# A change to a kernel

A Trainium2 kernel in raw Bass. Each change is traced through the code before it is run; then its result is given, and at the end why.

## The inputs

From the reference program:

~~~python
D_MODEL = 1024
BATCH = 1
SEQ = 256
DEPTH = 2
HEAD_DIM = 64
RET_DIM = D_MODEL // 4
RET_HEADS = RET_DIM // HEAD_DIM
RET_CHUNK = 128
SSD_DIM = D_MODEL // 2
SSD_HEADS = SSD_DIM // HEAD_DIM
SSD_GROUPS = 2
SSD_STATE = 64
SSD_CONV = 4
SSD_CHUNK = 128
SSD_CONV_DIM = SSD_DIM + 2 * SSD_GROUPS * SSD_STATE
SWA_DIM = D_MODEL // 4
SWA_HEADS = SWA_DIM // HEAD_DIM
SWA_KV_HEADS = 2
SWA_KV_DIM = SWA_KV_HEADS * HEAD_DIM
WINDOW = 128
REL_BUCKETS = 32
REL_MAX_DIST = WINDOW
MIX_DIM = RET_DIM + SSD_DIM + SWA_DIM
IN_SIZES = (RET_DIM, RET_DIM, RET_DIM, RET_DIM,
            SSD_DIM, SSD_CONV_DIM, SSD_HEADS,
            SWA_DIM, SWA_KV_DIM, SWA_KV_DIM)
IN_DIM = sum(IN_SIZES)
D_FF = 2816
N_EXPERTS = 8
TOP_K = 2
D_FF_EXPERT = 3584
N_DENSE = (DEPTH + 1) // 2
N_MOE = DEPTH // 2
DEEPNORM_ALPHA = (2 * DEPTH) ** 0.25
DEEPNORM_BETA = (8 * DEPTH) ** -0.25
LN_EPS = 1e-5
CHUNK = 64
N_MEM = 256
MLSTM_HEADS = 4
MLSTM_WIDTH = D_MODEL
QKV_BLOCK = 4
MLSTM_CONV = 4
def setup_inputs(seed=0):
    out = dict(first_inputs(seed))
    for name, value in second_inputs(seed + 1).items():
        if name != "x":
            out[name + "_2"] = value
    return out
def setup_inputs(seed=0):
    import zlib
    import numpy as np
    out = dict(_drawn_inputs(seed))
    spreads = {}
    factors = {'conv_b': 3.517,
     'ssd_norm_w': 2.783,
     'sinks': 7.304,
     'router_b': 4.965,
     'ml_conv_b_2': 3.308,
     'ml_norm_g_2': 6.043,
     'ml_skip_2': 8.0,
     'cv_ln_g_2': 4.883,
     'cv_ln_b_2': 5.718,
     'cv_b_pw_2': 3.518,
     'norm_x_2': 8.0,
     'norm_mem_2': 8.0,
     'norm_ffn_2': 2.706,
     'ffn_b_up_2': 2.691,
     'ffn_dw_b_2': 2.776,
     'final_norm_2': 2.786}
    for name, (base, spread) in spreads.items():
        noise = np.random.default_rng([zlib.crc32(name.encode()), seed]).standard_normal(out[name].shape)
        drawn = base * np.exp(spread * noise) if base else spread * noise
        out[name] = __import__('jax').numpy.asarray(drawn.astype(out[name].dtype))
    for name, factor in factors.items():
        out[name] = (out[name] * factor).astype(out[name].dtype)
    return out
~~~

## The kernel

This version passes the check below. Parts that the changes do not touch are left out, as marked.

~~~python
import math
import numpy as np
import concourse.bass as bass
from concourse import mybir
from contextlib import ExitStack
F32 = mybir.dt.float32
F32R = mybir.dt.float32r
I32 = mybir.dt.int32
ACT = mybir.ActivationFunctionType
ALU = mybir.AluOpType
AX = mybir.AxisListType.X
AP = bass.AP
D = 1024
S = 256
# ... lines 15 to 21 left out
NRAW = 4
NH = 3
USZ = 2048
ARENA = 16680
C_ID, C_INV, C_ONE, C_TRI, C_NEG, C_SW = 0, 128, 160, 288, 416, 672
C_DEC, C_BD, C_LOW, C_IOT, C_HOT = 800, 1824, 1856, 1920, 2048
# ... lines 28 to 56 left out
def param_rows(A):
    two = lambda nm: (nm + "0", nm + "1")
    rows = [(("c",), 8, A["c"].rearrange("a (r q) -> (a r) q", q=128))]
# ... lines 60 to 76 left out
def u_tm(w, k0, k1, key):
    return [(key, w[128 * k:128 * (k + 2), :].rearrange("(c p) n -> p c n", p=128)) for k in range(k0, k1, 2)]
def u_blk(w, n0, n1, key, kc=4):
    return [(key, w[128 * k:128 * (k + kc), n0:n1].rearrange("(c p) n -> p c n", p=128)) for k in range(0, 8, kc)]
N_PAIRS = 11
# ... lines 82 to 94 left out
def u_moe(wg, wu, wd):
    out = []
    for n in range(7 * NEXP + 1):
# ... lines 98 to 100 left out
        if n > 0:
            x, b = (n - 1) // 7, (n - 1) % 7
            out += u_tm(wd[x], 4 * b, 4 * b + 4, f"moe{x}d")
    return out
EARLY_KEYS = ((0, 1), (0, 2), (0, 3), (1, 2), (1, 3))
def stream_plan(A, mem):
# ... lines 107 to 110 left out
    for l in range(2):
        w = A["w_in"][l]
        out += u_fm(w, 2304, 2312, f"in{l}dt") + u_fm(w, 1536, 2304, f"in{l}x") + u_fm(w, 2312, 2568, f"in{l}q")
# ... lines 114 to 120 stand in the diff
            out += [("mf", mem)] + early(0)
            out += u_moe(A["expert_w_gate"][0], A["expert_w_up"][0], A["expert_w_down"][0])
    for l in range(2):
# ... lines 124 to 148 left out
        self.sem, self.unit, self.n, self.total, self.at = sem, unit, 0, 0, {}
    def up(self, *step):
        self.n += self.unit
        self.total = max(self.total, self.n)
        if step:
            assert self.at.setdefault(step, self.n) == self.n, step
        return self.sem, self.unit
    def __call__(self, *step):
        return self.sem, self.at[step] if counted[0] else 1
    def last(self):
        return self.sem, self.n
# ... lines 160 to 167 left out
def view(ap, *dims):
    return AP(ap.tensor, ap.offset, [list(ap.ap[0])] + [list(d) for d in dims])
# ... lines 170 to 172 left out
def emit_program(nc, ctx, A, out):
    signals = []
    def sig(name, unit=1):
        signals.append(Signal(ctx.enter_context(nc.semaphore(name)), unit))
        return signals[-1]
    def sb(name, shape, dt=F32):
        return ctx.enter_context(nc.sbuf_tensor(name, shape, dt))
    RAW = sb("RAW", [128, NRAW, USZ])
# ... lines 181 to 183 left out
    X2H, X2L = sb("X2H", [128, 8, 256], F32R), sb("X2L", [128, 8, 256], F32R)
    X = sb("X", [128, 2, D])
    CST = sb("CST", [128, C_HOT])
    PC = sb("PC", [128, 12 * 128])
    AR = sb("AR", [128, ARENA])
    MOD = sb("MOD", [128, 2, 48])
# ... lines 190 to 192 left out
    PS = ctx.enter_context(nc.psum_tensor("PS", [128, 8, 512], F32))
    ident = CST[:, C_ID:C_ID + 128]
    ones = CST[:, C_ONE:C_ONE + 128]
# ... lines 196 to 199 left out
    def ar(off, *shape):
        n = int(np.prod(shape))
        assert off + n <= ARENA, (off, shape)
        a = AR[:, off:off + n]
        if len(shape) == 2:
            a = a.rearrange("p (a b) -> p a b", a=shape[0])
        if len(shape) == 3:
            a = a.rearrange("p (a b c) -> p a b c", a=shape[0], b=shape[1])
        return a
# ... lines 209 to 226 left out
    SMT = sm(256)
    HSC, HSH = sm(8), sm(8)
# ... lines 229 to 236 left out
    ada_in = [sig(f"ada{i}", 16) for i in range(6)]
    hi, lo, used = sig("hi"), sig("lo"), sig("used")
    pe_fm, act_fm, dve_fm, act_ev, pe_tm = sig("pe_fm"), sig("act_fm"), sig("dve_fm"), sig("act_ev"), sig("pe_tm")
    pe_front, act_front, dve_front = sig("pe_front"), sig("act_front"), sig("dve_front")
    pe_ada, dve_ada = sig("pe_ada"), sig("dve_ada")
    pe_mix, act_mix, dve_mix, pool_mix = sig("pe_mix"), sig("act_mix"), sig("dve_mix"), sig("pool_mix")
    pe_res, act_res, dve_res = sig("pe_res"), sig("act_res"), sig("dve_res")
# ... lines 244 to 249 left out
    rows = param_rows(A)
# ... lines 251 to 256 left out
    for names, r, src in rows:
# ... lines 258 to 275 left out
    def pcol(name, i=0):
        o = pc_at[name] + i
        return PC[:, o:o + 1]
    def pcols(name, n, i=0):
        o = pc_at[name] + i
        return PC[:, o:o + n]
# ... lines 282 to 285 left out
    CH = {}
# ... lines 287 to 292 left out
    moe_first, moe_last = CH["moe0g"][0], CH["moe7d"][-1]
    ring, slot_of, before, held = [0, 1], [], [], {}
# ... lines 295 to 337 left out
    def split_hi(a):
        n = cursor["hi"]
        cursor["hi"] += 1
        if n < len(halved):
            i = halved[n]
            a.wait_ge(*raw[slot_of[i]](i))
            if n >= NH:
                a.wait_ge(*used(halved[n - NH]))
            a.activation(HI[:, n % NH, 0:size(i)], raw_at(i), ACT.Copy).then_inc(*hi.up(i))
    def split_lo(v):
        m = cursor["lo"]
        cursor["lo"] += 1
        if m < len(halved):
            i = halved[m]
            n = size(i)
            v.wait_ge(*hi(i))
            v.tensor_tensor(LO[:, m % NH, 0:n], raw_at(i), HI[:, m % NH, 0:n].bitcast(F32), ALU.subtract).then_inc(
                *lo.up(i))
# ... lines 356 to 366 left out
    def mm_down(t, i, LH, LL, banks, first, last, finished=None):
        h, l = hi_of(i), lo_of(i)
        def piece(c, tt, nb):
            ts, ns = slice(128 * tt, 128 * tt + 128), slice(512 * nb, 512 * nb + 512)
            return mm3(t, PS[:, banks[2 * tt + nb], :], LH(c)[:, ts], LL(c)[:, ts], h[:, c, ns], l[:, c, ns],
                       first and c == 0, last and c == 1)
        if last:
            for q in range(4):
                piece(0, q // 2, q % 2)
                z = piece(1, q // 2, q % 2)
                if q < 3:
                    z.then_inc(*pe_tm.up(finished, q))
        else:
            for c in range(2):
                for q in range(4):
                    z = piece(c, q // 2, q % 2)
        return z
    def mm_down_pair(t, pair, LH, LL, banks, finished):
        for q in range(4):
            ts, ns = slice(128 * (q // 2), 128 * (q // 2) + 128), slice(512 * (q % 2), 512 * (q % 2) + 512)
            for n, i in enumerate(pair):
                for c in range(2):
                    z = mm3(t, PS[:, banks[q], :], LH(n, c)[:, ts], LL(n, c)[:, ts], hi_of(i)[:, c, ns], lo_of(i)[:, c, ns],
                            False, n + c == 2)
                if n == 0 and q == 3:
                    z.then_inc(*used.up(i))
            if q < 3:
                z.then_inc(*pe_tm.up(finished, q))
        return z
# ... lines 396 to 413 left out
    def pe_gemm_tm(t, key, H, L, banks, ready, between=None):
        for j, i in enumerate(CH[key]):
            if between:
                between(j)
                if j == 3:
                    break
            t.wait_ge(*lo(i))
            t.wait_ge(*ready(j))
            if between and j == 2:
                t.wait_ge(*lo(CH[key][3]))
                t.wait_ge(*ready(3))
                mm_down_pair(t, CH[key][2:], lambda n, c: H[:, 4 + 2 * n + c, :], lambda n, c: L[:, 4 + 2 * n + c, :], banks,
                             key).then_inc(*used.up(CH[key][3]))
            else:
                mm_down(t, i, lambda c: H[:, 2 * j + c, :], lambda c: L[:, 2 * j + c, :], banks, j == 0, j == 3,
                        key).then_inc(*used.up(i))
# ... lines 430 to 439 left out
    def turn(t, parts):
        for d, s_ in parts:
            n = s_.shape[0]
            z = t.transpose(d, s_, ident[0:n, 0:n])
        return z
    XF = ar(0, 8, 256)
    def pe_to_fm(t, tag, src, banks, half=None, order=(0, 1, 2, 3), ready=None):
        for n, cp in enumerate(order):
            b = banks[cp % len(banks)]
            if n >= len(banks):
                t.wait_ge(*dve_fm(tag, "lo", order[n - len(banks)]))
            if half and cp % 2 == 0:
                t.wait_ge(*half(cp // 2))
            if ready:
                t.wait_ge(*ready(cp))
            turn(t, [(PS[:, b, 256 * ci + 128 * tt:256 * ci + 128 * tt + 128],
                      src[:, tt, 128 * (2 * cp + ci):128 * (2 * cp + ci) + 128])
                     for ci in range(2) for tt in range(2)]).then_inc(*pe_fm.up(tag, cp))
    def fm_bank(banks, cp, ci):
        return PS[:, banks[cp % len(banks)], 256 * ci:256 * ci + 256]
    def act_fm_scaled(a, tag, banks, H, scale, order=(0, 1, 2, 3)):
        for cp in order:
            a.wait_ge(*pe_fm(tag, cp))
            for ci in range(2):
                c = 2 * cp + ci
                z = a.activation(H[:, c, :], fm_bank(banks, cp, ci), ACT.Copy, scale=1.0 if scale(c) is None else scale(c))
            z.then_inc(*act_fm.up(tag, cp))
    def dve_fm_scaled(v, tag, banks, H, L, scale, order=(0, 1, 2, 3)):
        for cp in order:
            v.wait_ge(*act_fm(tag, cp))
            for ci in range(2):
                c = 2 * cp + ci
                h = H[:, c, :].bitcast(F32)
                if scale(c) is None:
                    z = v.tensor_tensor(L[:, c, :], fm_bank(banks, cp, ci), h, ALU.subtract)
                else:
                    z = v.scalar_tensor_tensor(L[:, c, :], fm_bank(banks, cp, ci), scale(c), h, ALU.mult, ALU.subtract)
            z.then_inc(*dve_fm.up(tag, "lo", cp))
    def act_fm_biased(a, tag, banks, func, scale, bias, cols=XF):
        for cp in range(4):
# ... lines 480 to 484 left out
    def dve_fm_biased(v, tag, H, L, cols=XF):
        for cp in range(4):
# ... lines 487 to 493 left out
        for cp in range(4):
# ... lines 495 to 504 left out
    def act_softplus(a, sa, sv, tmps, *step, between=None):
        x, tt, u, w, z = tmps
# ... lines 507 to 509 left out
        a.activation(tt, tt, ACT.Exp, scale=-1.0).then_inc(*sa.up(*step, "exp"))
# ... lines 511 to 514 left out
    def dve_softplus(v, sa, sv, dst, src, sign, tmps, *step, between=(None, None)):
        x, tt, u, w, z = tmps
# ... lines 517 to 522 left out
        if between[1]:
            between[1]()
        v.wait_ge(*sa(*step, "ln"))
# ... lines 526 to 532 left out
        v.tensor_tensor(w, w, tt, ALU.mult).then_inc(*sv.up())
        v.wait_ge(*sv.last())
        v.tensor_tensor(w, w, u, ALU.mult).then_inc(*sv.up())
        v.tensor_tensor(z, z, tt, ALU.mult).then_inc(*sv.up())
        v.wait_ge(*sv.last())
# ... lines 538 to 580 stand in the diff
            if q > 1:
                t.wait_ge(*dve_ada("sum", 0, q - 2))
            turn(t, [(PS[:, b, 128 * j:128 * j + 128], acc[:, 512 * q + 128 * j:512 * q + 128 * j + 128])
                     for j in range(4)]).then_inc(*pe_ada.up("turn", 0, q))
    def dve_ada_first(v, bank):
        for q in range(4):
            v.wait_ge(*pe_ada("turn", 0, q))
            v.tensor_reduce(MOD[:, 0, 4 * q:4 * q + 4], PS[:, bank + q % 2, :].rearrange("p (a n) -> p a n", a=4), AX,
                            ALU.add).then_inc(*dve_ada.up("sum", 0, q))
        v.wait_ge(*dve_ada.last())
# ... lines 591 to 608 stand in the diff
        z.then_inc(*dve_ada.up("mod", n))
    def sp_front(s):
        s.dma_start(CST[:, 0:C_ONE], A["cst"][:, 0:C_ONE]).then_inc(*cst0.up())
        for m in range(8):
            ada_load(s, m)
# ... lines 614 to 618 left out
    def pe_front_program(t):
        t.wait_ge(*cst0.all())
        t.wait_ge(*par0.all())
        turn(t, [(PS[:, 0, 0:128], PR[:, 0, :])]).then_inc(*pe_front.up("param", 0))
# ... lines 623 to 643 left out
        for tile, dst, src in row_dmas:
# ... lines 645 to 648 left out
        for src, n in ((A["dt_bias"], 16), (A["a_log"], 16), (A["d_skip"], 16), (A["sinks"], 8), (A["router_b"], 8),
                       (A["ml_b_gate_2"], 16)):
            a.dma_start(SROW[:, o:o + n], AP(src.tensor, src.offset, [[n, 1], [1, n]])).then_inc(*small.up())
            o += n
        for tile, dst, src in row_dmas:
# ... lines 654 to 675 left out
        a.activation(COS, ang, ACT.Sin, scale=0.5).then_inc(*act_front.up("cos"))
# ... lines 677 to 720 left out
    def act_late_params(a, n):
        if n == 0:
            a.wait_ge(*dve_fm(("f", 0), "lo", 3))
            a.dma_start(WR[:, :, :], A["router_w"][0].rearrange("(c p) n -> p c n", p=128)).then_inc(*misc.up())
        for dst, src in late_dmas[n::7]:
            a.dma_start(dst, src).then_inc(*par_late.up())
    def pe_late_params(t, g):
        if g == 0:
            t.wait_ge(*par_late.all())
        if g == 2:
            t.wait_ge(*act_front("late", 0))
        turn(t, [(PS[:, 2 + g % 2, 128 * (i - 4 * g):128 * (i - 4 * g) + r], PR2(i)[0:r, :])
                 for i in range(4 * g, min(4 * g + 4, 10)) for r in (min(128, late_n - 128 * i),)]).then_inc(
            *pe_front.up("late", g))
    def act_late_columns(a, parts):
        for g in parts:
# ... lines 737 to 757 stand in the diff
    def sp_gains(s, l, j):
        for q, nm in enumerate(("ln_g", "ln_b")):
            s.dma_start((LG2, LB2)[q] if l + j == 2 else LNR[:, q, :], AP(A[nm].tensor, A[nm].offset + (2 * l + j) * D, [[0, 128], [1, D]])).then_inc(
                *gains.up(l, j, q))
    def act_residual(a, l, j):
        act_rows(a, (l, j), GB)
    def dve_residual(v, l, j, key, between):
        v.wait_ge(*act_res("rows", (l, j), 1))
        for k in range(2):
            for nb in range(2):
                ns, q = slice(512 * nb, 512 * nb + 512), 2 * k + nb
                v.wait_ge(*bank_done(key, q))
                v.tensor_tensor(TT[:, k, ns], PS[:, 4 + q, :], GB[:, ns], ALU.mult).then_inc(*dve_res.up())
                v.wait_ge(*dve_res.last())
# ... lines 772 to 790 left out
    def dve_combine(v, l, j):
        nl, sc, sh = ((0, 32, 24), (1, 8, 0), (1, 32, 24))[2 * l + j]
        v.tensor_tensor(HSC, pcols(f"ln_g{l}{j}", 8), MOD[:, nl, sc:sc + 8], ALU.mult)
        v.tensor_tensor(HSH, pcols(f"ln_b{l}{j}", 8), MOD[:, nl, sc:sc + 8], ALU.mult).then_inc(*dve_res.up())
        v.wait_ge(*dve_res.last())
        v.tensor_tensor(HSH, HSH, MOD[:, nl, sh:sh + 8], ALU.add).then_inc(*dve_res.up("combined", l, j))
    R = ar(6144, 2, 1024)
# ... lines 798 to 810 left out
    O8, O8s = ar(15650, 8, 64), ar(16162, 8, 64)
# ... lines 812 to 814 left out
    mx, ng, den, ek = [SMT[:, 128 + 8 * i:136 + 8 * i] for i in range(4)]
    def halves(a):
        return a.rearrange("p (t h) -> p t h", t=2)
    def pe_mixer1(t, l):
# ... lines 819 to 822 left out
        ready = lambda q: dve_fm(("h", l), "lo", q)
        rows = lambda j, k: pe_gemm_blk(t, f"in{l}r{j}", k, X1H, X1L, [0, 1], ready)
# ... lines 825 to 942 left out
        for h in range(4):
            rv = lambda k: R[:, k, 512 + 64 * h:512 + 64 * h + 64]
# ... lines 945 to 947 left out
        z.then_inc(*pe_mix.up("inner", l))
        t.wait_ge(*act_mix("pt", l, 3))
        for h in range(4):
            av = lambda k: AVD[:, k, 64 * (h // 2):64 * (h // 2) + 64]
            t.matmul(PS[:, 7, 64 * h:64 * h + 64], PT1[:, h, 0:128], av(0), start=True, stop=True)
# ... lines 953 to 962 stand in the diff
                z = t.matmul(o, E8[:, h, 128 * k:128 * k + 128], xv(0), start=True, stop=(k == 0))
# ... lines 964 to 987 stand in the diff
            a.wait_ge(*used(CH[f"in{l}r{j}"][1]))
            for k in range(2):
                a.activation(dst[:, k, :], PS[:, k, :], fn).then_inc(*act_ev.up(f"in{l}r{j}", k))
        def ev_x(j):
            a.wait_ge(*used(CH[f"in{l}x"][j]))
            a.activation(XP[:, 2 * j:2 * j + 2, 3:259], PS[:, 4 + j % 2, :].rearrange("p (c n) -> p c n", c=2),
                         ACT.Copy).then_inc(*act_ev.up(f"in{l}x", j))
            split_hi(a)
        def silu_x(j):
            a.wait_ge(*dve_mix("conv", l, j))
            a.activation(XC1[:, 2 * j:2 * j + 2, :], XC1[:, 2 * j:2 * j + 2, :], ACT.Silu).then_inc(*act_mix.up("xc", l, j))
        def ev_xs(c):
            a.wait_ge(*pe_mix("xs", l, c))
# ... lines 1001 to 1062 left out
        for cp in range(2):
# ... lines 1064 to 1070 left out
        for h in range(4):
            a.activation(LG[:, h, 0:128], LG[:, h, 0:128], ACT.Exp, bias=ng[:, h:h + 1], accum_out=den[:, h:h + 1])
            z = a.activation(LG[:, h, 128:384], LG[:, h, 128:384], ACT.Exp, bias=ng[:, 4 + h:5 + h],
                             accum_out=den[:, 4 + h:5 + h])
        z.then_inc(*act_mix.up("probs", l))
# ... lines 1076 to 1081 left out
        probs(2)
        probs(3)
        a.activation(R[:, :, 768:1024], R[:, :, 768:1024], ACT.Silu).then_inc(*act_mix.up("rg", l))
# ... lines 1085 to 1107 stand in the diff
        def ada():
            if l == 0:
                ada_step(v, 8 + side[0])
                ada_step(v, 9 + side[0])
                side[0] += 2
        def conv(j):
            v.wait_ge(*act_ev(f"in{l}x", j))
            for k in range(4):
                for c in (2 * j, 2 * j + 1):
                    if k == 0:
                        z = v.tensor_scalar(XC1[:, c, :], XP[:, c, 0:256], pcol(f"conv_w{l}", c), pcol(f"conv_b{l}", c),
                                            ALU.mult, ALU.add)
                    else:
                        z = v.scalar_tensor_tensor(XC1[:, c, :], XP[:, c, k:k + 256], pcol(f"conv_w{l}", 6 * k + c),
# ... lines 1122 to 1145 left out
        def gate(g):
# ... lines 1147 to 1176 left out
        dve_softplus(v, act_mix, dve_mix, DTt, DTt, 1.0, (T8, U8, CS, CSN, AA), "dt", l,
                     between=(before_exp, lambda: conv(0)))
# ... lines 1179 to 1233 left out
        v.reciprocal(den, den).then_inc(*dve_mix.up("den", l))
# ... lines 1235 to 1238 left out
        if l == 0:
            dve_ada_sum(v, 1, 3)
        ada()
        v.wait_ge(*act_mix("xs", l, 3))
        v.tensor_tensor(XD.rearrange("p t (h d) -> p t h d", h=8), XS.rearrange("p t (h d) -> p t h d", h=8),
                        view(DTt, [8, 2], [1, 8], [0, 64]), ALU.mult).then_inc(*dve_mix.up("xd", l))
        h8 = lambda a: a.rearrange("p t (h d) -> p t h d", h=8)
        v.wait_ge(*dve_mix("xd", l))
# ... lines 1247 to 1257 stand in the diff
        v.wait_ge(*dve_mix.last())
        v.tensor_scalar(m8, m8, 1.0 / 64, None, ALU.mult).then_inc(*dve_mix.up())
        v.wait_ge(*dve_mix.last())
        v.tensor_tensor(O8, po, every8(m8), ALU.subtract).then_inc(*dve_mix.up())
        v.wait_ge(*dve_mix.last())
        v.tensor_tensor(O8s, O8, O8, ALU.mult).then_inc(*dve_mix.up())
        v.wait_ge(*dve_mix.last())
# ... lines 1265 to 1321 stand in the diff
        split_lo(v)
    RH3 = X2H[:, :, :].rearrange("p a b -> p (a b)").rearrange("p (s c n) -> p s c n", s=4, c=2)
    RL3 = X2L[:, :, :].rearrange("p a b -> p (a b)").rearrange("p (s c n) -> p s c n", s=4, c=2)
    SG = ar(6144, 2, 512)
    HF = ar(7168, 2, 512)
    PD = ar(4096, 2, 4, 258)
    CV = ar(6160, 2, 4, 256)
    def pe_ffn(t, key, tag, free_g, free_u, done, before_end, paired=False):
        n = 0
        for p in range(N_PAIRS + 1):
            if p < N_PAIRS:
                for half, nm in ((0, "g"), (1, "u")):
                    i, b = CH[key + nm][p], (p % 2) * 2 + half
                    t.wait_ge(*lo(i))
# ... lines 1336 to 1346 left out
            if p == N_PAIRS and paired:
                before_end()
                pair = CH[key + "d"][N_PAIRS - 2:]
# ... lines 1350 to 1355 left out
            for q in downs(p) if p < N_PAIRS or not paired else ():
                i = CH[key + "d"][q]
                t.wait_ge(*lo(i))
                t.wait_ge(*dve_ffn(key, "lo", q))
                if q == N_PAIRS - 1:
                    before_end()
                mm_down(t, i, lambda c: RH3[:, q % 3, c, :], lambda c: RL3[:, q % 3, c, :], [4, 5, 6, 7], q == 0,
                        q == N_PAIRS - 1, key + "d").then_inc(*used.up(i))
                done(n, p)
                n += 1
    def act_hidden(a, key, p, src):
        a.wait_ge(*dve_ffn(key, "hid", p))
        if p > 2:
            a.wait_ge(*used(CH[key + "d"][p - 3]))
        a.activation(RH3[:, p % 3].rearrange("p c n -> p (c n)"), src, ACT.Copy).then_inc(*act_ffn.up(key, "hi", p))
    def dve_hidden(v, key, p, src):
        v.wait_ge(*act_ffn(key, "hi", p))
# ... lines 1373 to 1380 stand in the diff
        s.wait_ge(*dve_ada("step", len(ADA) - 1))
        for k in range(2):
# ... lines 1383 to 1388 left out
    def pe_memory(t):
        t.wait_ge(*dve_two("normed", 1, "mem"))
        t.wait_ge(*act_res("rows", (0, 1), 1))
        for cp in range(4):
# ... lines 1393 to 1398 left out
        for cp in range(4):
# ... lines 1400 to 1428 left out
    def act_early_out(a, n):
        a.wait_ge(*act_ev("ek", n))
# ... lines 1431 to 1440 left out
    def pe_ffn1(t):
        def done(n, p):
# ... lines 1443 to 1454 stand in the diff
    def act_ffn1(a):
        a.wait_ge(*dve_res("combined", 0, 0))
        act_fm_biased(a, ("f", 0), [2, 3], ACT.Identity, lambda c: HSC[:, c:c + 1], lambda c: HSH[:, c:c + 1])
        split_hi(a)
        for p in range(N_PAIRS):
# ... lines 1460 to 1462 left out
            a.wait_ge(*used(CH["ffng"][p]))
# ... lines 1464 to 1479 left out
    def dve_ffn1(v):
        def done(n, p):
# ... lines 1482 to 1489 stand in the diff
            v.tensor_tensor(HF[:, p % 2, :], SG[:, p % 2, :], PS[:, (p % 2) * 2 + 1, :], ALU.mult).then_inc(
                *dve_ffn.up("ffn", "hid", p))
# ... lines 1492 to 1497 left out
        for p in range(1, N_PAIRS - 1):
# ... lines 1499 to 1501 left out
            if p < N_PAIRS - 2:
                done(3 * p + 1, p)
            if p in (1, 2):
# ... lines 1505 to 1511 stand in the diff
        split_lo(v)
        dve_memory(v)
# ... lines 1514 to 1521 left out
    GB2, LG2, LB2 = ar(14080, 1024), ar(15104, 1024), CST[:, C_DEC:C_DEC + 1024]
    CMP, CM2 = ar(9984, 2, 8, 8), ar(10112, 2, 8, 8)
    SCR, SHR = ar(12032, 1024), ar(13056, 1024)
# ... lines 1525 to 1533 left out
        for cp in range(4):
# ... lines 1535 to 1552 left out
    def act_router(a):
        a.wait_ge(*dve_res("combined", 1, 0))
        for cp in range(4):
            a.wait_ge(*pe_moe("xf", cp))
            for ci in range(2):
                c = 2 * cp + ci
                z = a.activation(XF[:, c, :], PS[:, cp, 256 * ci:256 * ci + 256], ACT.Identity, bias=HSH[:, c:c + 1],
                                 scale=HSC[:, c:c + 1])
# ... lines 1561 to 1573 left out
        for cp in (1, 3):
# ... lines 1575 to 1980 left out
    VF = ar(15624, 4, 256)
    QF, KF = ar(4336, 8, 256), ar(12552, 8, 256)
# ... lines 1983 to 2027 left out
    def fm_places(l):
        order = [(f"in2{l}m", j) for j in range(4)]
# ... lines 2030 to 2036 left out
    def pe_layer2(t, l):
        ready = lambda tag: lambda q: dve_fm((tag, l), "lo", q)
# ... lines 2039 to 2072 left out
        def gates(j, part, first, last):
            for k in range(2):
                for n, c in enumerate(part):
                    src = (QF, KF, VF)[j]
# ... lines 2077 to 2091 left out
        for cp in range(2):
# ... lines 2093 to 2099 left out
        for cp in range(2, 4):
# ... lines 2101 to 2106 left out
        for cp in range(2):
            product(0, cp, XC, 0, act_two("qkv", 2, cp + 2, l))
        chunk(f"in2{l}a", 3, X1H, X1L)
        for cp in range(2, 4):
# ... lines 2111 to 2113 left out
        for cp in range(4):
# ... lines 2115 to 2192 left out
        for cp in range(4):
# ... lines 2194 to 2248 left out
    def act_layer2(a, l):
        places = fm_places(l)
        def ev_bias(key, j, dst, func, name, off, pad=0):
# ... lines 2252 to 2277 left out
        def first_taps(j):
            a.wait_ge(*dve_two("glu", j, l))
            for c in (2 * j, 2 * j + 1):
                z = a.activation(UC[:, c, :], UP[:, c, 0:256], ACT.Identity, bias=pcol(f"cv_dw_b{l}", c),
                                 scale=pcol(f"cv_dw_w{l}", c))
# ... lines 2283 to 2294 left out
        for j in range(4):
            ev_bias(f"in2{l}m", j, XM, ACT.Identity, f"b_in{l}", 0, 3)
            a.wait_ge(*act_ev(f"in2{l}m", j))
            for c in (2 * j, 2 * j + 1):
                z = a.activation(XC[:, c, :], XM[:, c, 0:256], ACT.Identity, bias=pcol(f"ml_conv_b{l}", c),
                                 scale=pcol(f"ml_conv_w{l}", c))
# ... lines 2301 to 2328 left out
        for cp in range(4):
# ... lines 2330 to 2378 left out
        for cp in range(4):
# ... lines 2380 to 2390 left out
        for _ in range(3):
# ... lines 2392 to 2414 left out
        for _ in range(3):
# ... lines 2416 to 2445 left out
    def dve_layer2(v, l):
# ... lines 2447 to 2506 left out
        dve_softplus(v, act_two, dve_two, SPF, GA, -1.0, soft, "soft", l,
                     between=(lambda: conv_taps(5), lambda: conv_taps(3)))
# ... lines 2509 to 2575 left out
        for cp in range(4):
# ... lines 2577 to 2645 left out
        for _ in range(3):
# ... lines 2647 to 2651 left out
        for _ in range(4):
# ... lines 2653 to 2680 left out
        for _ in range(3):
# ... lines 2682 to 2688 left out
        for p in range(N_PAIRS):
            for q in range(2):
                v.wait_ge(*act_ffn(key, "pad", p, q))
                for ci in range(2):
                    c = 22 * q + 2 * p + ci
                    s_, dst = PD[:, p % 2, 2 * q + ci, :], CV[:, p % 2, 2 * q + ci, :]
# ... lines 2695 to 2771 left out
    def pool_residual(g, l, j):
        for k in range(2):
            g.wait_ge(*dve_res("var", l, j, k))
            pool_rsqrt(g, RS[:, k:k + 1], MV[:, k, 1:2], LN_EPS, "res", l, j, k)
    def gpsimd_program(g):
# ... lines 2777 to 2779 left out
        for l in range(2):
            g.wait_ge(*dve_fm(("h", l), "lo", 3))
# ... lines 2782 to 2788 stand in the diff
                pool_rms(g, "mem", dst=RSM)
                pool_residual(g, 0, 1)
    def gpsimd_program2(g):
        pool_last_norm(g)
        for l in range(2):
            pool_rms(g, "mix", l)
            g.wait_ge(*dve_fm(("n1", l), "lo", 3))
# ... lines 2796 to 2798 left out
            pool_rsqrt(g, R8s, view(MV8[:, 1:2], [2, 8]), LN_EPS, "heads", l)
# ... lines 2800 to 2802 left out
            pool_rms(g, "ffn", l)
            g.wait_ge(*dve_fm(("nf", l), "lo", 3))
# ... lines 2805 to 2815 stand in the diff
                    sp_memory_cols(s, l, pe_two("scores", 3, l))
                if i == CH[f"mld{l}"][2]:
                    sp_early_keys(s, l)
            if i == CH["ek"][3]:
                sp_memory_cols(s, "next", used(CH["xv0"][3]))
            n = i - CH["ffng"][0] - 8
# ... lines 2822 to 2829 stand in the diff
            if i == CH["ffng"][0] + 33:
                sp_memory(s)
# ... lines 2832 to 2838 left out
            for k in SIDE_AFTER.get(i, ()):
                ada_load(s, 8 + 2 * k)
                ada_load(s, 9 + 2 * k)
# ... lines 2842 to 2901 left out
def kernel(**inputs):
# ... lines 2903 to 2905 left out
    arrays, A = {}, {}
    for name in _INS:
        a = np.ascontiguousarray(inputs[name])
        arrays[f"in_{name}_dram"] = a
        A[name] = nc.dram_tensor(f"in_{name}_dram", a.shape, mybir.dt.from_np(a.dtype), kind="ExternalInput").ap()
    a = constants()
    arrays["in_cst_dram"] = a
    A["cst"] = nc.dram_tensor("in_cst_dram", a.shape, mybir.dt.float32, kind="ExternalInput").ap()
# ... lines 2914 to 2917 left out
~~~

## The check

Each version is built for the chip and then run in the instruction-level simulator with its race detector on. The run must end, and the outputs must be finite and agree with the reference within bounds. A version can fail by a data race, a semaphore race, a deadlock, NaN or inf, wrong values, a read of memory that it has not written, or a refusal by the build. The simulator fills memory that was never written with NaN and refuses most reads of bytes that still belong to an earlier tile.

## Change 1, to the kernel above

~~~diff
--- before.py
+++ after.py
@@ -114,7 +114,7 @@
         out += u_fm(w, 2568, 2696, f"in{l}k") + u_fm(w, 2696, 2824, f"in{l}v")
         for j in range(3):
             out += u_blk(w, 512 * j, 512 * j + 512, f"in{l}r{j}")
-        out += u_tm(A["w_out"][l], 0, 8, f"out{l}")
+        out += u_tm(A["w_out"][l], 6, 8, f"out{l}") + u_tm(A["w_out"][l], 0, 6, f"out{l}")
         if l == 0:
             out += u_ffn(A["ffn_w_gate"][0], A["ffn_w_up"][0], A["ffn_w_down"][0], 0, "ffn")
         else:
@@ -538,43 +538,63 @@
         v.tensor_tensor(w, w, z, ALU.add).then_inc(*sv.up())
         v.wait_ge(*sv.last())
         v.scalar_tensor_tensor(dst, x, 0.0, w, ALU.max, ALU.add).then_inc(*sv.up(*step))
-    ADA, ADA_OF = [], []
-    for blocks, cols, slots, accs in (([(0, 0)], 2048, [ar(8192 + 2048 * i, 2048) for i in range(4)], [ar(2304, 2048)]),
-                                      ([(0, 1), (0, 2)], 1024, [RAW[:, 2, 0:1024], RAW[:, 2, 1024:2048]], [RAW[:, 3, :]]),
-                                      ([(1, 0), (1, 1), (1, 2)], 2048, [ar(8192, 2048), ar(10240, 2048)],
-                                       [ar(12288, 2048), ar(14336, 2048)])):
-        m0 = len(ADA)
-        for n, (l, b) in enumerate(blocks):
+    ADA, ADA_OF, ADA_SUM = [], {}, ((0, 0, 16), (0, 16, 16), (0, 32, 8), (1, 0, 16), (1, 16, 16), (1, 32, 16), (0, 40, 8))
+    STAGE = ([ar(8192 + 2048 * i, 2048) for i in range(4)], [RAW[:, 2, 0:1024], RAW[:, 2, 1024:2048]],
+             [ar(8192, 2048), ar(10240, 2048)])
+    SUMMED = (ar(2304, 2048), RAW[:, 3, :], RAW[:, 3, 0:1024], ar(12288, 2048), ar(14336, 2048), ar(12288, 2048),
+              ar(5120, 1024))
+    SAME_SUM = {2: 1, 5: 3}
+    def ada_plan():
+        last, stage_m = {}, [[], [], []]
+        def step(n, stage, parts):
+            m, slots = len(ADA), STAGE[stage]
+            k = len(stage_m[stage])
+            ADA.append((n, parts, (0, 4, 0)[stage] + k % len(slots), slots[k % len(slots)],
+                        stage_m[stage][k - len(slots)] if k >= len(slots) else None, last.get((n, parts[0][1]))))
+            stage_m[stage].append(m)
+            last[n, parts[0][1]] = ADA_OF[n] = m
+        for k in range(8):
+            step(0, 0, ((k, 0, 2048),))
+        for k in range(8):
+            for c0 in (0, 1024):
+                step(1, 1, ((k, c0, 1024),))
+        for k in range(8):
+            step(2, 1, ((k, 0, 1024),))
+        for n in (3, 4, 5):
             for k in range(8):
-                for c0 in range(0, 2048, cols):
-                    m = len(ADA) - m0
-                    ADA.append((l, b, k, c0, cols, (4 if cols < 2048 else 0) + m % len(slots), slots[m % len(slots)], accs[n % len(accs)],
-                                len(ADA) - len(slots) if m >= len(slots) else None,
-                                len(ADA_OF) - len(accs) if n >= len(accs) else None))
-            ADA_OF.append(len(ADA) - 1)
-    ADA1 = ADA_OF[2] + 1
+                step(n, 2, ((k, 0, 2048),))
+            for k in ((0,), (2,), (4, 6))[n - 3]:
+                step(6, 2, ((k, 0, 1024), (k + 1, 0, 1024)))
+    ada_plan()
+    ADA1 = 32
     def ada_load(s, m):
-        l, b, k, c0, cols, sl, slot, acc, prev, _ = ADA[m]
+        n, parts, sl, slot, prev, _ = ADA[m]
+        l, q, _ = ADA_SUM[n]
+        k, c0, cols = parts[0]
         if prev is not None:
             s.wait_ge(*dve_ada("step", prev))
         elif m == ADA1:
             s.wait_ge(*dve_res("z", 0, 0, 1))
-        o = 2048 * b + c0
-        s.dma_start(slot, A["w_ada"][l][128 * k:128 * k + 128, o:o + cols]).then_inc(*ada_in[sl].up(m))
+        o, r = 128 * q + c0, 128 * len(parts)
+        s.dma_start(slot.rearrange("p (c n) -> p c n", n=cols) if len(parts) > 1 else slot,
+                    A["w_ada"][l][128 * k:128 * k + r, o:o + cols].rearrange("(c p) n -> p c n", p=128) if len(parts) > 1
+                    else A["w_ada"][l][128 * k:128 * k + r, o:o + cols]).then_inc(*ada_in[sl].up(m))
     def ada_step(v, m):
-        l, b, k, c0, cols, sl, slot, acc, _, acc_user = ADA[m]
+        n, parts, sl, slot, _, before_ = ADA[m]
         v.wait_ge(*ada_in[sl](m))
-        o = acc[:, c0:c0 + cols]
-        if k == 0:
-            if acc_user is not None:
-                v.wait_ge(*pe_ada("sum", acc_user))
-            v.wait_ge(*act_front("param", 0))
-            v.tensor_scalar(o, slot, pcol("c", 0), None, ALU.mult).then_inc(*dve_ada.up("step", m))
-        else:
-            v.wait_ge(*dve_ada("step", m - (2 if cols < 2048 else 1)))
-            v.scalar_tensor_tensor(o, slot, pcol("c", k), o, ALU.mult, ALU.add).then_inc(*dve_ada.up("step", m))
+        for i, (k, c0, cols) in enumerate(parts):
+            o, src = SUMMED[n][:, c0:c0 + cols], slot[:, cols * i:cols * i + cols]
+            if k == 0:
+                if n in SAME_SUM:
+                    v.wait_ge(*pe_ada("sum", SAME_SUM[n]))
+                v.wait_ge(*act_front("param", 0))
+                z = v.tensor_scalar(o, src, pcol("c", 0), None, ALU.mult)
+            else:
+                v.wait_ge(*(dve_ada.last() if i else dve_ada("step", before_)))
+                z = v.scalar_tensor_tensor(o, src, pcol("c", k), o, ALU.mult, ALU.add)
+            z.then_inc(*(dve_ada.up("step", m) if i + 1 == len(parts) else dve_ada.up()))
     def pe_ada_first(t, bank):
-        acc = ADA[ADA_OF[0]][7]
+        acc = SUMMED[0]
         t.wait_ge(*dve_ada("step", ADA_OF[0]))
         for q in range(4):
             b = bank + q % 2
@@ -591,18 +611,18 @@
         v.tensor_tensor(MOD[:, 0, 0:16], MOD[:, 0, 0:16], pcols("b_ada0", 16, 0), ALU.add).then_inc(*dve_ada.up())
         v.wait_ge(*dve_ada.last())
         v.tensor_scalar(MOD[:, 0, 8:16], MOD[:, 0, 8:16], 1.0, None, ALU.add).then_inc(*dve_ada.up("mod", 0))
-    def pe_ada_sum(t, n, bank):
-        acc = ADA[ADA_OF[n]][7]
+    def pe_ada_sum(t, n, bank, at=0):
         t.wait_ge(*dve_ada("step", ADA_OF[n]))
-        for j in range(16):
-            z = t.matmul(PS[:, bank, j:j + 1], acc[:, 128 * j:128 * j + 128], ones[:, 0:1], start=True, stop=True)
+        for j in range(ADA_SUM[n][2]):
+            z = t.matmul(PS[:, bank, at + j:at + j + 1], SUMMED[n][:, 128 * j:128 * j + 128], ones[:, 0:1], start=True,
+                         stop=True)
         z.then_inc(*pe_ada.up("sum", n))
-    def dve_ada_sum(v, n, bank):
-        l, b = ADA[ADA_OF[n]][0:2]
+    def dve_ada_sum(v, n, bank, at=0):
+        l, q0, r = ADA_SUM[n]
         v.wait_ge(*pe_ada("sum", n))
-        z = v.tensor_tensor(MOD[:, l, 16 * b:16 * b + 16], PS[:, bank, 0:16], pcols(f"b_ada{l}", 16, 16 * b), ALU.add)
+        z = v.tensor_tensor(MOD[:, l, q0:q0 + r], PS[:, bank, at:at + r], pcols(f"b_ada{l}", r, q0), ALU.add)
         for q in (8, 16, 32, 40):
-            if 16 * b <= q < 16 * b + 16:
+            if q0 <= q < q0 + r:
                 z.then_inc(*dve_ada.up())
                 v.wait_ge(*dve_ada.last())
                 z = v.tensor_scalar(MOD[:, l, q:q + 8], MOD[:, l, q:q + 8], 1.0, None, ALU.add)
@@ -737,21 +757,14 @@
             o, n = late_at + 512 * g, min(512, late_n - 512 * g)
             a.wait_ge(*pe_front("late", g))
             a.activation(PC[:, o:o + n], PS[:, 2 + g % 2, 0:n], ACT.Copy).then_inc(*act_front.up("late", g))
-    DG = ar(5120, 8, 128)
-    def dve_diag(v, tag, cols):
-        for c in range(8):
-            z = v.tensor_scalar(DG[:, c, :], ident, cols[:, c:c + 1], None, ALU.mult)
-        z.then_inc(*dve_res.up("diag", tag))
-    def pe_rows(t, tag):
-        t.wait_ge(*dve_res("diag", tag))
+    def pe_rows(t, tag, cols, bank=0):
         for h in range(2):
-            for c in range(4):
-                z = t.matmul(PS[:, h, 128 * c:128 * c + 128], ones, DG[:, 4 * h + c, :], start=True, stop=True)
-            z.then_inc(*pe_res.up("rows", tag, h))
-    def act_rows(a, tag, dst):
+            turn(t, [(PS[:, bank + h, 128 * c:128 * c + 128], view(cols[:, 4 * h + c:4 * h + c + 1], [0, 128]))
+                     for c in range(4)]).then_inc(*pe_res.up("rows", tag, h))
+    def act_rows(a, tag, dst, bank=0):
         for h in range(2):
             a.wait_ge(*pe_res("rows", tag, h))
-            a.activation(dst[:, 512 * h:512 * h + 512], PS[:, h, :], ACT.Copy).then_inc(*act_res.up("rows", tag, h))
+            a.activation(dst[:, 512 * h:512 * h + 512], PS[:, bank + h, :], ACT.Copy).then_inc(*act_res.up("rows", tag, h))
     LNR = ar(2048, 2, 1024)
     GB = ar(4096, 1024)
     TT = ar(0, 2, 1024)
@@ -953,10 +966,12 @@
             t.matmul(PS[:, 7, 256 + 64 * h:256 + 64 * h + 64], PT1[:, h, 128:256], av(0), start=True, stop=False)
             z = t.matmul(PS[:, 7, 256 + 64 * h:256 + 64 * h + 64], PT1[:, h, 256:384], av(1), start=False, stop=True)
         z.then_inc(*pe_mix.up("pv", l))
-        t.wait_ge(*act_ev(f"in{l}r2", 1))
-        pe_rows(t, (l, 0))
-        t.wait_ge(*dve_mix("gate", l, 1))
-        for k in range(2):
+        def turn_mix(cp):
+            t.wait_ge(*dve_mix(("swa", "retout", "ssd", "ssd")[cp], l))
+            turn(t, [(PS[:, MIX_BANKS[cp], 256 * ci + 128 * tt:256 * ci + 128 * tt + 128],
+                      R[:, tt, 128 * (2 * cp + ci):128 * (2 * cp + ci) + 128])
+                     for ci in range(2) for tt in range(2)]).then_inc(*pe_fm.up(("mix", l), cp))
+        def y(k):
             for h in range(8):
                 xv = lambda j: XD[:, j, 64 * h:64 * h + 64]
                 o = PS[:, 4 + k, 64 * h:64 * h + 64]
@@ -964,24 +979,47 @@
                 if k:
                     z = t.matmul(o, E8[:, h, 256:384], xv(1), start=False, stop=True)
             z.then_inc(*pe_mix.up("y", l, k))
+        def out_rows(n):
+            i = CH[f"out{l}"][n]
+            t.wait_ge(*lo(i))
+            t.wait_ge(*dve_fm(("mix", l), "lo", n))
+            mm_down(t, i, lambda c: X2H[:, 2 * n + c, :], lambda c: X2L[:, 2 * n + c, :], [4, 5, 6, 7], n == 0,
+                    False).then_inc(*used.up(i))
+        t.wait_ge(*act_ev(f"in{l}r2", 1))
+        t.wait_ge(*dve_ada("mod", 4 if l else 1))
+        pe_rows(t, (l, 0), MOD[:, l, 16:24])
+        t.wait_ge(*dve_mix("gate", l, 1))
+        y(0)
+        turn_mix(0)
+        y(1)
+        turn_mix(1)
+        t.wait_ge(*dve_mix("gated", l, 1))
+        t.wait_ge(*act_mix("qt", l, 1))
+        out_rows(0)
         t.wait_ge(*act_res("rows", (l, 0), 1))
-        pe_to_fm(t, ("mix", l), R, [2, 3, 0, 1], order=MIXED,
-                 ready=lambda cp: dve_mix("retout", l) if cp == 0 else dve_mix("swa", l) if cp == 3 else dve_mix("ssd", l))
-        def between(j):
-            if l == 1 and j == 1:
-                t.wait_ge(*dve_fm(("mix", 1), "lo", 3))
-                pe_rows(t, "scale")
-            if l == 1 and j == 2:
-                t.wait_ge(*act_res("rows", "scale", 1))
-                pe_rows(t, "shift")
-            if l == 1 and j == 3:
-                t.wait_ge(*act_res("rows", "shift", 1))
-                pe_rows(t, "gate")
-        pe_gemm_tm(t, f"out{l}", X2H, X2L, [4, 5, 6, 7], lambda j: dve_fm(("mix", l), "lo", j), between)
-        if l == 0:
-            pe_ada_sum(t, 2, 1)
+        turn_mix(2)
+        turn_mix(3)
+        if l == 1:
+            t.wait_ge(*dve_fm(("mix", 1), "lo", 1))
+            t.wait_ge(*dve_res("combined", 1, 0))
+            pe_rows(t, "scale", HSC, 2)
+        out_rows(1)
+        if l == 1:
+            t.wait_ge(*dve_fm(("mix", 1), "lo", 3))
+            pe_rows(t, "shift", HSH)
+            t.wait_ge(*act_res("rows", "scale", 1))
+            t.wait_ge(*dve_ada("mod", 5))
+            pe_rows(t, "gate", MOD[:, 1, 40:48], 2)
+        else:
+            pe_ada_sum(t, 2, 2)
+        pair = CH[f"out{l}"][2:]
+        for n in range(2):
+            t.wait_ge(*lo(pair[n]))
+            t.wait_ge(*dve_fm(("mix", l), "lo", 2 + n))
+        mm_down_pair(t, pair, lambda n, c: X2H[:, 4 + 2 * n + c, :], lambda n, c: X2L[:, 4 + 2 * n + c, :], [4, 5, 6, 7],
+                     f"out{l}").then_inc(*used.up(pair[1]))
     SQR = ar(10770, 2, 512)
-    MIXED = (0, 3, 1, 2)
+    MIX_BANKS = (2, 3, 0, 1)
     LGB = (6, 3, 7, 2)
     def act_mixer1(a, l):
         def rows(j, dst, fn):
@@ -1085,23 +1123,29 @@
         rows(2, SZ, ACT.Silu)
         act_residual(a, l, 0)
         split_hi(a)
-        for k in range(2):
+        def squares(k):
             a.wait_ge(*dve_mix("gated", l, k))
             for g in range(2):
                 z = a.activation(SQR[:, k, 256 * g:256 * g + 256], XS[:, k, 256 * g:256 * g + 256], ACT.Square,
                                  scale=1.0 / 16, accum_out=m4[:, 2 * k + g:2 * k + g + 1])
-        z.then_inc(*act_mix.up("ssdvar", l))
-        act_fm_scaled(a, ("mix", l), [2, 3, 0, 1], X2H, lambda c: pcol(f"ssd_norm{l}", c - 2) if 2 <= c < 6 else None, MIXED)
+            z.then_inc(*act_mix.up("ssdvar", l, k))
+        mixed = lambda *cps: act_fm_scaled(a, ("mix", l), MIX_BANKS, X2H, lambda c: pcol(f"ssd_norm{l}", c - 4) if c > 3 else None,
+                                           cps)
+        mixed(0)
+        squares(0)
+        mixed(1)
+        squares(1)
+        mixed(2, 3)
+        if l == 1:
+            act_rows(a, "scale", SCR, 2)
         split_hi(a)
         if l == 1:
-            act_rows(a, "scale", SCR)
             act_memory_cols(a, "router", 0, raw[slot_of[CH["mf"][0]]](CH["mf"][0]), raw_cols(CH["mf"][0]))
+            act_rows(a, "shift", SHR)
+            act_rows(a, "gate", GB2, 2)
+        split_hi(a)
         split_hi(a)
         if l == 1:
-            act_rows(a, "shift", SHR)
-        split_hi(a)
-        if l == 1:
-            act_rows(a, "gate", GB2)
             act_small(a)
     def dve_mixer1(v, l):
         side = [0]
@@ -1247,11 +1291,10 @@
         v.tensor_tensor(h8(XS), h8(XS), view(dsk[:, l, :], [0, 2], [1, 8], [0, 64]), ALU.mult).then_inc(*dve_mix.up("skip", l))
         ada()
         split_lo(v)
+        if l == 1:
+            dve_combine(v, 1, 0)
         gate(0)
         gate(1)
-        v.wait_ge(*pe_mix("pt", l, 3))
-        dve_diag(v, (l, 0), MOD[:, l, 16:24])
-        ada()
         v.wait_ge(*pe_mix("inner", l))
         po = PS[:, 6, :].rearrange("p (a b) -> p a b", a=8)
         v.tensor_reduce(m8, po, AX, ALU.add).then_inc(*dve_mix.up())
@@ -1265,57 +1308,45 @@
         v.tensor_reduce(v8, O8s, AX, ALU.add).then_inc(*dve_mix.up())
         v.wait_ge(*dve_mix.last())
         v.tensor_scalar(v8, v8, 1.0 / 64, None, ALU.mult).then_inc(*dve_mix.up("retvar", l))
-        v.wait_ge(*dve_mix("skip", l))
-        for k in range(2):
+        def gated(k):
             v.wait_ge(*pe_mix("y", l, k))
             v.tensor_tensor(XS[:, k, :], PS[:, 4 + k, :], XS[:, k, :], ALU.add).then_inc(*dve_mix.up())
             v.wait_ge(*act_ev(f"in{l}r2", k))
             v.wait_ge(*dve_mix.last())
             v.tensor_tensor(XS[:, k, :], XS[:, k, :], SZ[:, k, :], ALU.mult).then_inc(*dve_mix.up("gated", l, k))
-        v.wait_ge(*act_mix("rg", l))
+        mixed = lambda *cps: dve_fm_scaled(v, ("mix", l), MIX_BANKS, X2H, X2L,
+                                           lambda c: pcol(f"ssd_norm{l}", c - 4) if c > 3 else None, cps)
         v.wait_ge(*pe_mix("pv", l))
         v.wait_ge(*dve_mix("den", l))
-        R4 = R[:, :, 768:1024].rearrange("p t (h d) -> p t h d", h=4)
+        v.tensor_tensor(R[:, :, 0:256].rearrange("p t (h d) -> p t h d", h=4),
+                        PS[:, 7, :].rearrange("p (t h d) -> p t h d", t=2, h=4), view(den, [4, 2], [1, 4], [0, 64]),
+                        ALU.mult).then_inc(*dve_mix.up("swa", l))
+        v.wait_ge(*dve_mix("skip", l))
+        gated(0)
+        v.wait_ge(*act_mix("rg", l))
         v.wait_ge(*pool_rs("ret", l))
         v.tensor_tensor(O8, O8, every8(v8), ALU.mult).then_inc(*dve_mix.up())
         v.wait_ge(*dve_mix.last())
-        v.tensor_tensor(R[:, :, 0:256], R[:, :, 768:1024], O8.rearrange("p (t h) d -> p t (h d)", t=2),
+        v.tensor_tensor(R[:, :, 256:512], R[:, :, 768:1024], O8.rearrange("p (t h) d -> p t (h d)", t=2),
                         ALU.mult).then_inc(*dve_mix.up("retout", l))
-        v.wait_ge(*dve_mix.last())
-        v.tensor_tensor(R4, PS[:, 7, :].rearrange("p (t h d) -> p t h d", t=2, h=4), view(den, [4, 2], [1, 4], [0, 64]),
-                        ALU.mult).then_inc(*dve_mix.up("swa", l))
-        if l == 0:
-            ada()
-        else:
-            split_lo(v)
+        mixed(0)
+        gated(1)
+        mixed(1)
+        split_lo(v)
+        v.wait_ge(*dve_mix("retout", l))
         v.wait_ge(*pool_rs("ssd", l))
-        v.tensor_tensor(R[:, :, 256:768].rearrange("p t (g d) -> p t g d", g=2),
+        v.tensor_tensor(R[:, :, 512:1024].rearrange("p t (g d) -> p t g d", g=2),
                         XS.rearrange("p t (g d) -> p t g d", g=2), view(m4, [2, 2], [1, 2], [0, 256]),
                         ALU.mult).then_inc(*dve_mix.up("ssd", l))
-        dve_fm_scaled(v, ("mix", l), [2, 3, 0, 1], X2H, X2L, lambda c: pcol(f"ssd_norm{l}", c - 2) if 2 <= c < 6 else None,
-                      MIXED)
-        if l == 1:
-            dve_combine(v, 1, 0)
-            v.wait_ge(*dve_res("combined", 1, 0))
-            dve_diag(v, "scale", HSC)
-        if l == 0:
-            split_lo(v)
         ada()
-        split_lo(v)
-        if l == 1:
-            v.wait_ge(*pe_res("rows", "scale", 1))
-            dve_diag(v, "shift", HSH)
+        mixed(2, 3)
+        split_lo(v)
         ada()
         split_lo(v)
-        if l == 1:
-            v.wait_ge(*pe_res("rows", "shift", 1))
-            dve_diag(v, "gate", MOD[:, 1, 40:48])
-        ada()
-        split_lo(v)
-        ada()
+        split_lo(v)
         def last_sum():
             if l == 0:
-                dve_ada_sum(v, 2, 1)
+                dve_ada_sum(v, 2, 2)
                 v.wait_ge(*dve_ada("mod", 2))
                 dve_combine(v, 0, 0)
         dve_residual(v, l, 0, f"out{l}", last_sum)
@@ -1373,8 +1404,6 @@
         v.tensor_tensor(RL3[:, p % 3].rearrange("p c n -> p (c n)"), src,
                         RH3[:, p % 3].rearrange("p c n -> p (c n)").bitcast(F32), ALU.subtract).then_inc(
             *dve_ffn.up(key, "lo", p))
-    def ada_of(n):
-        return ADA1 + n - (n > 8) - (n > 17) - (n > 26)
     MEM, MSQ, MT = ar(8192, 2, 1024), ar(10240, 2, 1024), ar(13602, 8, 256)
     MEM_BANKS = (0, 1, 3, 2)
     def sp_memory(s):
@@ -1443,12 +1472,14 @@
             if n in (9, 18, 28):
                 t.wait_ge(*dve_ffn("ffn", "hid", p - 1))
                 pe_ada_sum(t, 2 + n // 9, 2 * ((p + 1) % 2))
+            if n == 28:
+                pe_ada_sum(t, 6, 2 * ((p + 1) % 2), 16)
         def before_end():
-            t.wait_ge(*dve_ada("mod", 5))
+            t.wait_ge(*dve_ada("mod", 6))
             t.wait_ge(*dve_ffn("ffn", "hid", N_PAIRS - 1))
             pe_late_params(t, 0)
             pe_late_params(t, 1)
-            pe_rows(t, (0, 1))
+            pe_rows(t, (0, 1), MOD[:, 0, 40:48])
         pe_to_fm(t, ("f", 0), X, [2, 3], lambda nb: dve_res("z", 0, 0, nb))
         pe_ffn(t, "ffn", ("f", 0), lambda p: act_ffn("ffn", "silu", p) if p not in (2, 5) else dve_ada("mod", 3 + p // 3),
                lambda p: dve_ffn("ffn", "hid", p), done, before_end, True)
@@ -1482,8 +1513,8 @@
             if n in (10, 19):
                 dve_ada_sum(v, 2 + n // 9, 2 * ((p + 1) % 2))
             split_lo(v)
-            if n < 27 and n not in (8, 17, 26):
-                ada_step(v, ada_of(n))
+            if n < 28:
+                ada_step(v, ADA1 + n)
         def hidden(p):
             v.wait_ge(*act_ffn("ffn", "silu", p))
             v.wait_ge(*used(CH["ffnu"][p]))
@@ -1505,7 +1536,7 @@
                 dve_gains(v, 0, 0, p - 1)
         split_lo(v)
         dve_ada_sum(v, 5, 2)
-        dve_diag(v, (0, 1), MOD[:, 0, 40:48])
+        dve_ada_sum(v, 6, 2, 16)
         dve_combine(v, 0, 1)
         hidden(N_PAIRS - 1)
         split_lo(v)
@@ -2782,7 +2813,7 @@
             g.memset(XP[:, :, 0:3], 0.0).then_inc(*pool_mix.up("pad", l))
             g.wait_ge(*dve_mix("retvar", l))
             pool_rsqrt(g, v8, v8, LN_EPS, "ret", l)
-            g.wait_ge(*act_mix("ssdvar", l))
+            g.wait_ge(*act_mix("ssdvar", l, 1))
             pool_rsqrt(g, m4, m4, LN_EPS, "ssd", l)
             pool_residual(g, l, 0)
             if l == 0:
@@ -2805,11 +2836,11 @@
             g.memset(PD[:, :, :, 0:2], 0.0).then_inc(*pool_two.up("ffnpad", l))
         pool_final(g)
     SIDE_AFTER = {1: (0,), 4: (1,), 5: (2,), 6: (3,), 8: (4,), 10: (5,), 11: (6,), 12: (7,), 13: (8,), 14: (9,),
-                  15: (10, 11, 12), 16: (13, 14, 15)}
+                  15: (10, 11)}
     def sp_stream(s, first, last):
         for i in range(first, last):
             for l in range(2):
-                if i == (moe_first if l else CH["out0"][3] + 1):
+                if i == (moe_first if l else CH["out0"][3] + 3):
                     s.wait_ge(*dve_fm(("mix", l), "lo", 3))
                     sp_gains(s, l, 0)
                 if i == CH[f"in2{l}s"][1]:
@@ -2822,8 +2853,8 @@
             if n == -1:
                 ada_load(s, ADA1)
                 ada_load(s, ADA1 + 1)
-            if 0 <= n < 24 and n not in (8, 17):
-                ada_load(s, ada_of(n) + 2)
+            if 0 <= n < 26:
+                ada_load(s, ADA1 + n + 2)
             if i == CH["ffnd"][10] + 7:
                 s.wait_ge(*dve_res("x", 0, 0, 1))
                 sp_gains(s, 0, 1)
~~~

### Trace

1. Hunks in order.
- `stream_plan`: the `out{l}` units become rows 768:1024, then 0:768.
- ADA tables: 7 sums, `SUMMED`, `STAGE`, slot semaphores 0-3, 4-5 and 0-1. Sum 6 accumulates in `ar(5120,1024)`.
- `pe_ada_sum`/`dve_ada_sum`: a column offset `at`.
- `pe_rows`: transposes of a step-0 view replace the `DG` matmuls and gain a bank argument.
- `pe_mixer1`: `y`, `turn_mix`, `out_rows`, pair; banks 0-7.
- ACT mixer: `squares`, `mixed`, rows.
- DVE mixer: `R` layout swa/ret/ssd, fewer `ada()`, earlier `dve_combine`.
- FFN1: sum 6 in bank 2, columns 16:24; 28 steps.
- Pool waits `ssdvar,1`. SP: `SIDE_AFTER`, gains two units later, new load bounds.

2. Do layout and weights agree? `R[:, :, 0:256]` is swa (weight rows 768:1024), 256:512 is ret (rows 0:256), 512:1024 is ssd (rows 256:768). The units arrive as 6, 0, 2, 4, the same order. The norm applies at `c > 3` with index 0..3, so values agree.

3. `R` overwrites. Swa overwrites columns 0:256 after DVE waited `inner` and `pv`. Ssd overwrites 512:768 (`rv`, read by `inner`) and 768:1024, read by `retout`, which is waited. The writes to R are ordered.

4. ADA counts: 8 + 16 + 8 = 32 = `ADA1`. Stage 2 has 8+1+8+1+8+2 = 28, so m = 32..59. DVE's `n < 28` does 32..59. Loads are two at n = -1, then 34..59 for n = 0..25. The `ada()` calls drop from 16 to 12: one after the diag, the l == 0 one and two later go. `SIDE_AFTER` ends at k = 11, m = 23+8 = 31. The counts match.

5. ADA ranges: sum 2 starts at column 128*32 = 4096 with 1024 columns; sum 6 at 5120, ending at 6144. `SAME_SUM` covers `RAW[:,3]` and `ar(12288)`. Sum 5 starts at m = 50, which is `done(18)`, after PE's sum 3 at n = 9. A two-part step orders its own read-after-write through `dve_ada.last()`. Sum 4 ends at m = 48, `done(16)`, before PE's n = 18.

6. Late loads: can SP and DVE lock? Load 59 is issued at unit offset 33; its slot wait is step 57, `done(25)`. For q from 1 on, step q needs the load at unit offset q+6, the same distance the old code had for q up to 7. `sp_memory` follows the load and waits for step 59 at `done(27)`. PE's n = 28 wait on step 59 needs only DVE work that precedes it, given that the HI ring lets splits run at most three units past `used`. The ring code is left out, but printed lines show no cycle.

7. `pe_rows`: the view has partition dim plus `[0,128]`; `in[j,i] = col[j]`, so each transpose gives `out[i,j] = col[j]`, the wanted broadcast row. The operand is SBUF fp32, output fp32 into PSUM. The removed diag waits are replaced by `dve_ada("mod",1)` or 4, `combined`, `mod` 5 and `mod` 6. The writers of the values that `pe_rows` reads from `MOD`, `HSC` and `HSH` are named there.

8. Mixer cycle check. PE: rows, `y(0)`, turn 0 (needs swa), `y(1)`, turn 1 (needs retout), `out_rows(0)`. DVE: swa, `gated(0)`, retout, `mixed(0)`, `gated(1)`, `mixed(1)`, `split_lo`, ssd. ACT: rows, one split, `mixed(0)`, `squares(0)`, `mixed(1)`, `squares(1)`, `mixed(2,3)`. Each wait refers to earlier work. Split counts stay at four on DVE and 1+3 on ACT. Ssd waits for Pool, which waits for `ssdvar,1`. No cycle is found.

9. For l = 1, scale rows go to banks 2 and 3 after `lo 1`. Shift goes to 0 and 1 after `lo 3`. Gate returns to 2 and 3 after rows "scale" 1. Banks 4-7 are rewritten after `gated,1`, which follows DVE's reads of 4, 5, 6 and 7, plus `qt,1`. `mm_down_pair` signals `used` for both units and `pe_tm` for q < 3. PSUM reuse in the mixer is guarded.

10. `GB` = 4096:5120 may now be written before DVE's gates finish, since `pe_rows` no longer waits for the diag. PE's earlier readers are still ahead of it in order. Which tensors the gates read there stands in left-out lines.

11. `squares(0)` still waits only for `gated(0)`, as in the old loop, so its concurrency with `y(1)` is unchanged. `dve_combine` for l = 1 overwrites `HSC` and `HSH`, whose previous use fed the mixer input already consumed.

12. Sums 5 and 6 share bank 2: at n = 28 PE issues `pe_ada_sum(5)` and then sum 6 at column 16. DVE's `dve_ada_sum(v,5,2)` waits only for `pe_ada("sum",5)` and reads columns 0:16. Is sum 6's write ordered with that read? No semaphore does it. The bytes are disjoint, but the Trainium skill's PSUM page says two engines in one bank and quadrant collide even on disjoint columns.

13. How near are they in time? Sum 6 needs step 59 from `done(27)`; DVE then runs a whole `split_lo` before reading sum 5. That split likely depends on a HI slot freed by PE's unit 28, hence an ACT pass and a DVE pass of up to 2048 columns each, about 4 µs together. PE's eight one-column products should finish inside that. The overlap is possible by the rules yet unlikely on the simulated schedule. A byte-level check sees no overlap either.

14. SP gains: the wait on `dve_fm(("mix",0),"lo",3)` moves from unit `out0[3]+1` to +3, which lets SP stage the units that DVE's fourth split may need. `LNR` stays untouched before that wait.

15. Weighing: layout, counts, chains and waits close. The riskiest new access is bank 2's columns 16:24 beside the read of 0:16; `split_lo(v)` before `dve_ada_sum(v, 5, 2)` separates them only in time. The earlier `GB` write is second. The forecast is a pass, with a race as the main alternative.

Verdict before the run: it passes the check (chance of passing: 62 in 100).

### Result

The version failed with a data race.

~~~text
PsumBankConflict: PSUM bank conflict (core 0): DVE READ(PS) and the earlier PE WRITE(PS) both use PSUM bank 2, partitions 0-31, and nothing orders them: the earlier instruction is PE instruction #1993 and engine DVE is only synchronized with PE instructions through #1985.
Prior Instruction I-7543 :  PE Matmult out=[dt.float32@PS_set+1047:[[4096, 128], [1, 1]]] in=[dt.float32@CST_set+160:[[2048, 128], [1, 1]], dt.float32@AR_set+6016:[[16680, 128], [1, 128]]] start_tensor_calc=True stop_tensor_calc=True tile_size=(128, 128) tile_position=(0, 0)  update:S[pe_ada]++1
Current Instruction I-3716 : DVE TensorTensor wait:S[pe_ada]>=9 out=[dt.float32@MOD_set+80:[[96, 128], [1, 16]]] in=[dt.float32@PS_set+1024:[[4096, 128], [1, 16]], dt.float32@PC_set+88:[[1536, 128], [1, 16]]] op=AluOpType.add  update:S[dve_ada]++1
~~~

## Trying a fix

Step 12 found this fault. PE instruction #1993 is sum 6's last product, column 23 of bank 2; DVE's sum 5 read of columns 0:16 waits only for `pe_ada` 9, PE through #1985. That read must also wait for sum 6's signal.

~~~diff
--- before.py
+++ after.py
@@ -1536,4 +1536,5 @@
                 dve_gains(v, 0, 0, p - 1)
         split_lo(v)
+        v.wait_ge(*pe_ada("sum", 6))
         dve_ada_sum(v, 5, 2)
         dve_ada_sum(v, 6, 2, 16)
~~~

The added wait puts every product of sums 5 and 6 before either DVE read of bank 2. PE issues both sums at `n == 28` and needs only steps DVE has already done, so no cycle arises. PE's next writes there wait for `mod` 6. The remaining risk is a later fault in layer 1's mixer, where `SCR` and `GB` are written earlier and their neighbours stand in left-out lines. Chance of passing: 77 in 100.

The patched version failed with a data race.

~~~text
PsumBankConflict: PSUM bank conflict (core 0): PE WRITE(PS) and the earlier Activation READ(PS) both use PSUM bank 3, partitions 0-31, and nothing orders them: the earlier instruction is Activation instruction #314 and engine PE is only synchronized with Activation instructions through #310. Two engines may not access one 2048-byte PSUM bank within the same 32-partition quadrant at the same time, reads included and whether or not their bytes overlap (here partitions 0-127 on Activation and 0-127 on PE): the bank is one single-ported RAM per partition and the hardware does not arbitrate. On trn2 the NEFF runs to completion and NRT reports TRAINIUM_NC_ERROR_TYPE_PSUM_COLLISION (NRT_EXEC_COMPLETED_WITH_ERR, code 1004), a colliding read can return corrupted data and a colliding Activation or DVE write is mostly dropped; measured for every pairing of a PE write, an Activation read or write and a DVE read or write in one block, clean across quadrants and across banks. Order the two with a semaphore wait, or put them on different banks. (neuron-cc's scheduler fences such pairs, in a pass co
~~~

### A second try, on top of the first

The first try's cause was right: the sum 6 conflict is gone, and another fault now shows. Activation #314 is the bank 3 read, PE the later writer, and PE knows Activation only through #310. The printed ACT reads of bank 3 in the mixer's tail are `mixed(1)`, ordered by `lo` 1, "scale" row half 1, awaited before "gate", and "gate" half 1, awaited nowhere printed. The change moved "gate" to banks 2 and 3; the old code kept all three rows in 0 and 1. The writer is likely left-out PE work after the mixer, such as the early keys or the router. A repair can order ACT's "gate" reads before PE's later writes. A wait after the `out1` pair covers every such writer and both banks, and keeps the pair free to run.

~~~diff
--- before.py
+++ after.py
@@ -1019,4 +1019,6 @@
         mm_down_pair(t, pair, lambda n, c: X2H[:, 4 + 2 * n + c, :], lambda n, c: X2L[:, 4 + 2 * n + c, :], [4, 5, 6, 7],
                      f"out{l}").then_inc(*used.up(pair[1]))
+        if l == 1:
+            t.wait_ge(*act_res("rows", "gate", 1))
     SQR = ar(10770, 2, 512)
     MIX_BANKS = (2, 3, 0, 1)
~~~

PE leaves layer 1's mixer only after ACT has copied both "gate" halves, so later writes to banks 2 and 3 follow those reads. ACT's copies need only PE work issued before the pair, so no cycle should arise. `act_res` increments beyond the counted one follow it on ACT. What remains is a further hidden fault: the earlier writes to `SCR`, `SHR` or `GB2`, or left-out users of the moved banks. Chance of passing: 77 in 100.

The patched version passed the check.

The pass confirms that both waits together leave no conflict the check can find; the patched version was not run on a chip. Both are real orderings, so the patch cures both faults. It gives up the overlap of DVE's sum 5 read with sum 6, and of PE's work after the mixer with ACT's "gate" copies. The second message names neither line: that Activation #314 is the second "gate" copy was inferred from the printed lines, and that the writer stands after the mixer was a guess at left-out lines. The pass fits both.

## Why change 1 failed

The rule is from the message and from the Trainium skill's PSUM page: two engines' accesses to one bank and quadrant must be ordered, even on disjoint columns. Before the change each late sum had its bank to itself, and DVE waited for that sum's own signal.

The second fault falls under the same rule across a phase boundary. When rows move to other banks, the reads of those banks must be ordered before whatever PE writes there next, also beyond the function that the change edits. The old code kept the "gate" rows in banks 0 and 1. The change put them in 2 and 3, and no printed wait makes PE's later writes follow ACT's last copy. Which later PE line writes there stands in left-out code; that a wait at the end of `pe_mixer1` brought the pass bears out a PE write after the mixer.

A chip would be harmed whenever the accesses overlap: the page gives `PSUM_COLLISION` and mostly wrong data for colliding reads. How often they would overlap on a chip was not measured here.

The trace in hindsight. Step 12 found the exact pair and rule of the first fault. Step 13 then closed it on time, assuming that DVE reaches the read late. The opposite case was not tried: nothing printed makes PE issue its two sums before `split_lo(v)` ends. If the split ends first, DVE stands at the `pe_ada` wait, and sum 5's own increment starts the read beside sum 6's matmuls. The splits' `used` dependency, even if real, orders nothing that PE issues after sum 5.

Step 13's remark that a byte-level check sees no overlap is no ground for a pass, because the detector works by bank and partitions. Step 15 ranked an unordered pair as unlikely, although the check asks for order and not for distance in time.

Step 9 followed the "gate" rows into banks 2 and 3 and stopped there. It checked the waits before that write, but not the next PE write after ACT's read, which the old guards for banks 0 and 1 need not cover. The patched version supplies that order as well. The counts of steps 4 and 5 (32 and 28 steps, sum 5 from m = 50) hold.

To carry over. When a PE result is packed into a PSUM bank already in use, or moved to another bank, check both sides: each read by another engine and each PE write in the same bank and quadrant must be ordered, in one direction or the other. That holds for the writes issued just after the awaited signal and for the next write in a later phase. Disjoint columns and a likely delay do not order the pair.
